# Two-stack network of FFN, delta-rule, latent, differential, cross and mLSTM layers

A Trainium2 kernel in raw Bass, and a series of changes to it. Each change is traced through the code, then its result is given.

Weights arrive as slabs in the five-slot `ring`, and TensorE multiplies them against activations held in SBUF, leaving results in PSUM banks that VectorE or ScalarE read out. The first stack runs `DEPTH` layers of gated FFN, delta rule, latent attention and a second FFN; the second stack runs forgetting, differential, cross and mLSTM layers. VectorE also builds the adaptive modulation, taking 144 blocks through the three-slot `aring` into `sums`, at turns that the table `TURN` sets. Each engine has its own instruction stream, TensorE, ScalarE and VectorE each have their own `Count`, and counted semaphores such as `inputs_for_act`, `functions_for_dve`, `operands_of_dve` and `operands_of_act` order them. Explicit drains order dependent work inside VectorE and ScalarE.

## The inputs

The reference program's inputs, by name, type and shape:

~~~text
x: float32 [1, 256, 1024]
c: float32 [1, 1024]
positions: int32 [1, 256]
ada_w: float32 [2, 1024, 9216]
ada_b: float32 [2, 9216]
norm_ffn1: float32 [2, 1024]
ffn1_w1: float32 [2, 1024, 2816]
ffn1_w3: float32 [2, 1024, 2816]
ffn1_w2: float32 [2, 2816, 1024]
norm_mix: float32 [2, 1024]
w_in: float32 [2, 1024, 6864]
gdn_conv: float32 [2, 4, 3072]
gdn_a_log: float32 [2, 8]
gdn_dt_bias: float32 [2, 8]
gdn_out_gain: float32 [2, 128]
mla_q_lat_gain: float32 [2, 384]
mla_kv_lat_gain: float32 [2, 256]
mla_w_q_up: float32 [2, 384, 1536]
mla_w_kv_up: float32 [2, 256, 2048]
mla_q_norm: float32 [2, 192]
mla_k_norm: float32 [2, 192]
w_branch_a: float32 [2, 1024, 1024]
w_branch_b: float32 [2, 1024, 1024]
w_out: float32 [2, 1024, 1024]
norm_ffn2: float32 [2, 1024]
ffn2_w1: float32 [2, 1024, 2816]
ffn2_w3: float32 [2, 1024, 2816]
ffn2_w2: float32 [2, 2816, 1024]
mem_2: float32 [1, 256, 1024]
mix_norm_2: float32 [2, 1024]
xattn_norm_2: float32 [2, 1024]
mem_norm_2: float32 [2, 1024]
ffn_norm_2: float32 [2, 1024]
attn_w_in_2: float32 [1, 1024, 3080]
attn_fox_bf_2: float32 [1, 8]
diff_lq1_2: float32 [1, 64]
diff_lk1_2: float32 [1, 64]
diff_lq2_2: float32 [1, 64]
diff_lk2_2: float32 [1, 64]
diff_subln_2: float32 [1, 128]
attn_w_out_2: float32 [1, 1024, 1024]
mlstm_w_in_2: float32 [1, 1024, 3080]
mlstm_conv_qk_2: float32 [1, 4, 1024]
mlstm_b_i_2: float32 [1, 4]
mlstm_b_f_2: float32 [1, 4]
mlstm_head_norm_2: float32 [1, 1024]
mlstm_w_out_2: float32 [1, 1024, 1024]
xattn_wq_2: float32 [2, 1024, 1024]
xattn_wkv_2: float32 [2, 1024, 2048]
xattn_wo_2: float32 [2, 1024, 1024]
ffn_w_up_2: float32 [2, 1024, 5632]
ffn_conv_w_2: float32 [2, 3, 5632]
ffn_conv_b_2: float32 [2, 5632]
ffn_w_down_2: float32 [2, 2816, 1024]
final_norm_2: float32 [1024]
~~~

## The kernel

This version passes the check below. Parts that the changes do not touch are left out, as marked.

~~~python
from contextlib import ExitStack
import math
import numpy as np
import concourse.bass as bass
from concourse import mybir
F32 = mybir.dt.float32
I32 = mybir.dt.int32
ALU = mybir.AluOpType
ACT = mybir.ActivationFunctionType
AXX = mybir.AxisListType.X
P = 128
T = 256
D = 1024
KD = D // P
DEPTH = 2
DFF = 2816
NF = DFF // P
EPS = 1e-6
RING = 5
AHEAD = 3
TPS = 16
NEG = -1e30
GH = 8
MH = 8
FH = 8
DH = 4
LH = 4
XH = 4
FILL_NORMS = (28, 20)
FILL_DECAY, FILL_T, FILL_X = 16, 4, 4
FILL_MLA = (12, 24, 20)
XSCALE = 1.0 / 16
LAMBDA_INIT = 0.8 - 0.6 * math.exp(0.0)
SLABS_1 = 33 + 17 + 3 + 8 + 4 + 3 + 2 + 4 + 4 + 33
SLABS_2 = 2 * (9 + 4 + 4 + 16 + 33)
SLABS = DEPTH * SLABS_1 + SLABS_2
ADA = 72
def ada_turns():
    turn = {b: 0 for b in range(16)}
    turn |= {16 + n: 1 + n * 21 // 36 for n in range(36)}
    turn |= {52 + n: 23 + n // 2 for n in range(20)}
    turn |= {72 + n: 33 + n for n in range(12)}
    turn |= {84 + n: SLABS_1 - 33 + n // 2 for n in range(60)}
    return turn
TURN = ada_turns()
_C1 = dict(ada_b=72, norm_ffn1=8, norm_mix=8, norm_ffn2=8, conv=96, a_neg=1, dt=1, out_gain=1,
           q_lat_gain=3, kv_lat_gain=2, qn_nope=1, qn_rope=1, kn_nope=1, kn_rope=1)
_C2 = dict(mix=8, xattn=8, mem=8, ffn=8, cw=3 * 44, cb=44)
_CS = dict(c=8, fox_bf=1, subln=1, mconv=32, b_i=1, b_f=1, head=8, final=8,
           lq1=64, lk1=64, lq2=64, lk2=64)
_CK = dict(ones=128, ident=128, cmask=512, bmask=512, upper=128, levels=7 * 128, rot=128, half=256,
           freq=1)
def columns(table):
    at, out = 0, {}
    for name, n in table.items():
        out[name] = (at, at + n)
        at += n
    return out, at
C1, N1 = columns(_C1)
C2, N2 = columns(_C2)
CS, NS = columns(_CS)
CK, NK = columns(_CK)
EVENTS = ("slab_used", "bank_free", "products_for_dve", "products_for_act", "operands_of_dve", "operands_of_act",
          "inputs_for_act", "functions_for_dve")
class Count:
    def __init__(self):
        self.seen = {n: 0 for n in EVENTS}
    def value(self, name, more=0):
        return self.seen[name] + more
    def next(self, name, n=1):
        self.seen[name] += n
        return self.seen[name]
def build(nc, wstream, astream, crow, xT, memT, pos, par1, par2, pars, const, outT):
    ctx = ExitStack()
    with ctx:
        def sb(name, shape, dt=F32):
            return ctx.enter_context(nc.sbuf_tensor(name, shape, dt))
        def sem(name):
            return ctx.enter_context(nc.semaphore(name))
        ring = sb("ring", [P, RING, TPS * P])
        x = sb("x", [P, KD, T])
        h = sb("h", [P, KD, T])
        sq = sb("sq", [P, KD, T])
        kst = sb("kst", [P, NK])
        p1 = sb("p1", [P, DEPTH, N1])
        p2 = sb("p2", [P, DEPTH, N2])
        psm = sb("psm", [P, NS])
        mods = sb("mods", [P, 72])
        mulc = sb("mulc", [P, 48])
        aring = sb("aring", [P, AHEAD, D])
        condb = sb("condb", [P, D])
        sums = sb("sums", [P, DEPTH * ADA])
        cosT = sb("cosT", [P, T])
        sinT = sb("sinT", [P, T])
        std = sb("std", [P, T])
        ms = sb("ms", [P, T])
        small = sb("small", [P, 256])
        epsc = sb("epsc", [P, 2])
        zero8 = sb("zero8", [P, 8])
        cbuf = sb("cbuf", [P, 2, T + 3])
        arena = sb("arena", [P, 26200])
        psum = ctx.enter_context(nc.psum_tensor("psum", [P, 8, 512], F32))
        def K(name):
            a, b = CK[name]
            return kst[:, a:b]
        ones, ident, upper, rot = K("ones"), K("ident"), K("upper"), K("rot")
        level = [kst[:, CK["levels"][0] + P * s:CK["levels"][0] + P * (s + 1)] for s in range(7)]
        half = [kst[:, CK["half"][0] + P * s:CK["half"][0] + P * (s + 1)] for s in range(2)]
        now = [0]
        def C(name, j=0, n=1):
            a = C1[name][0] + j
            return p1[:, now[0], a:a + n]
        def L2(layer, name, j=0):
            a = C2[name][0] + j
            return p2[:, layer, a:a + 1]
        def S(name, j=0):
            a = CS[name][0] + j
            return psm[:, a:a + 1]
        def area(at, *shape):
            n = int(np.prod(shape))
            v = arena[:, at:at + n]
            if len(shape) == 1:
                return v
            names = "abcd"[:len(shape)]
            kw = {m: s for m, s in zip(names, shape)}
            return v.rearrange(f"p ({' '.join(names)}) -> p {' '.join(names)}", **kw)
        hidden = area(0, NF, T)
        gate4 = area(6144, 4, T)
        qkv = area(0, 24, T)
        zg = area(6144, 8, T)
        gates = area(8192, 16, T)
        lat = area(12288, 6, T)
        ba = area(13824, 2, T)
        TMP = 14336
        posi = area(TMP + 2 * T, T).bitcast(I32)
        MT = area(TMP, 8, P)
        TI = area(TMP + 1024, 8, P)
        TTI = area(TMP + 2048, 8, P)
        XB = area(TMP + 3072, 8, P)
        EBS = [area(TMP + 4096, 8, P), area(TMP + 9216, 8, P)]
        QK = area(TMP + 5120, 8, P)
        DT = area(TMP + 6144, 8, P)
        vtok = area(TMP + 7168, 8, P)
        vn = area(TMP + 8192, 8, P)
        RB = area(TMP + 9216, 4, P)
        ktok = area(TMP + 9728, 4, P)
        SB = area(TMP + 10240, 4, P)
# ... lines 148 to 156 left out
        LB = area(TMP + 6144, 2, 2, 2, T)
        PT = area(TMP + 8192, 2, 2, T)
# ... lines 159 to 169 left out
        GC, BC, NEG_EG = 0, 16, 32
        MX, NM, SM, RC = 64, 72, 80, 88
        FC, EM = 96, 112
        LAM = 128
        def bank(b, n=1, w=512):
            return psum[:, b:b + n, 0:w]
# ... lines 176 to 194 left out
        def col(at, b, n=1):
            return small[:, at + b:at + b + n]
# ... lines 197 to 263 left out
        def _(pe):
            cnt = Count()
            at = [0]
            def slab_wait(i):
                pe.wait_ge(landed[i % RING], 16 * (i // RING + 1))
            def tile_at(slot, t, n=P):
                return ring[:, slot, t * P:t * P + n]
            def fresh():
                pe.wait_ge(bank_free, cnt.value("bank_free"))
            def linear(nt, kt, rhs, event=None, tps=TPS, burst=False):
                fresh()
                left = nt * kt
                t = 0
                job = 0
                for n in range(nt):
                    if n % 2 == 0:
                        if job >= 3 and not burst:
                            pe.wait_ge(bank_free, cnt.value("bank_free", job - 2))
                        job += 1
                    out = psum[:, (job - 1) % 4, (n % 2) * T:(n % 2 + 1) * T]
                    for k in range(kt):
                        if event and n == 0:
                            pe.wait_ge(sems[event], cnt.next(event))
                        if t == 0:
                            slab_wait(at[0])
                        mm = pe.matmul(out, lhsT=tile_at(at[0] % RING, t), rhs=rhs(k), start=k == 0,
                                       stop=k == kt - 1)
                        t += 1
                        left -= 1
                        if t == tps or left == 0:
                            mm.then_inc(slab_used, 1)
                            at[0] += 1
                            t = 0
                cnt.seen["bank_free"] += job
            def pairs(rhs, event):
                cnt.seen[event] += KD
                for s in range(NF):
                    slot = at[0] % RING
                    slab_wait(at[0])
                    if s >= 3:
                        pe.wait_ge(bank_free, cnt.value("bank_free", s - 2))
                    elif s == 0:
                        fresh()
                    for n in range(2):
                        for k in range(KD):
                            if s == 0 and n == 0:
                                pe.wait_ge(sems[event], cnt.value(event, k + 1 - KD))
                            mm = pe.matmul(psum[:, s % 4, n * T:(n + 1) * T],
                                           lhsT=tile_at(slot, n * KD + k), rhs=rhs(k), start=k == 0,
                                           stop=k == KD - 1)
                    mm.then_inc(slab_used, 1)
                    at[0] += 1
                cnt.seen["bank_free"] += NF
            def tokens_out(nslab, lhs):
                fresh()
                for j in range(nslab):
                    slab_wait(at[0])
                    if j >= 3:
                        pe.wait_ge(bank_free, cnt.value("bank_free", j - 2))
                    for t in range(2):
                        for k in range(KD):
                            mm = pe.matmul(psum[:, j % 4, t * T:(t + 1) * T],
                                           lhsT=lhs(k)[:, t * P:(t + 1) * P],
                                           rhs=ring[:, at[0] % RING, k * T:(k + 1) * T], start=k == 0,
                                           stop=k == KD - 1)
                    mm.then_inc(slab_used, 1)
                    at[0] += 1
                cnt.seen["bank_free"] += nslab
            def norm(kt, squared=False, sq=sq):
                if not squared:
                    pe.wait_ge(operands_of_dve, cnt.next("operands_of_dve"))
                for k in range(kt):
                    if squared and k % 2 == 0:
                        pe.wait_ge(operands_of_act, cnt.next("operands_of_act"))
                    mm = pe.matmul(psum[:, 7, 0:T], lhsT=ones, rhs=sq[:, k], start=k == 0, stop=k == kt - 1)
                mm.then_inc(products_for_act, 1)
# ... lines 340 to 344 left out
            def attention(kind):
                units = heads_plan(kind)
                n = len(units)
                for i in range(n + 2):
                    if i < n:
                        for m, (qs, ks) in enumerate(units[i]["maps"]):
                            for t in range(2):
                                for a in range(len(qs)):
                                    mm = pe.matmul(psum[:, i % 2 * 2 + m, t * T:(t + 1) * T],
                                                   lhsT=qs[a][:, t * P:(t + 1) * P], rhs=ks[a],
                                                   start=a == 0, stop=a == len(qs) - 1)
                        mm.then_inc(products_for_dve, 1)
                    if 0 <= i - 1 < n:
                        u = units[i - 1]
                        pe.wait_ge(operands_of_dve, cnt.next("operands_of_dve"))
                        for t in range(2):
                            for k in range(2):
                                if u["causal"] and k > t:
                                    continue
                                mm = pe.transpose(psum[:, 4 + (i - 1) % 2, k * T + t * P:k * T + (t + 1) * P],
                                                  LB[:, (i - 1) % 2, 0, t, k * P:(k + 1) * P], ident)
                        mm.then_inc(products_for_act, 1)
                    if 0 <= i - 2 < n:
                        u = units[i - 2]
                        j = i - 2
                        pe.wait_ge(operands_of_act, cnt.next("operands_of_act"))
                        for d in range(len(u["v"][0])):
                            bk = 6 + (j // 2 % 2 if kind == "fox" else j % 2)
                            out = psum[:, bk, d * T:(d + 1) * T]
                            pe.matmul(out, lhsT=u["v"][0][d], rhs=PT[:, j % 2, 0], start=u["start"],
                                      stop=False, skip_group_check=True)
                            c = P if u["causal"] else 0
                            mm = pe.matmul(out[:, c:T], lhsT=u["v"][1][d], rhs=PT[:, j % 2, 1, c:T],
                                           start=False, stop=u["stop"], skip_group_check=True)
                        if u["out"]:
                            mm.then_inc(products_for_dve, 1)
                pe.wait_ge(operands_of_dve, cnt.next("operands_of_dve"))
# ... lines 382 to 388 left out
            def filler(nt):
                total, base, first = nt * KD, cnt.value("bank_free"), at[0]
                done = [0]
                def fill(tiles):
                    for f in range(done[0], min(done[0] + tiles, total)):
                        job, n, k = f // TPS, f // KD % 2, f % KD
                        if f % TPS == 0:
                            slab_wait(first + job)
                            if job >= 2:
                                pe.wait_ge(bank_free, base + (job - 1))
                        mm = pe.matmul(psum[:, 6 + job % 2, n * T:(n + 1) * T],
                                       lhsT=tile_at((first + job) % RING, f % TPS), rhs=h[:, k], start=k == 0,
# ... lines 401 to 494 left out
            def mla():
# ... lines 496 to 512 left out
                for src in range(2):
                    fill(FILL_MLA[src])
                    pe.wait_ge(operands_of_dve, cnt.next("operands_of_dve"))
                    for i in range(MH):
                        out = psum[:, i // 2, i % 2 * T:(i % 2 + 1) * T]
                        pe.matmul(out, lhsT=ones, rhs=sq[:, i], start=True, stop=False)
                        mm = pe.matmul(out, lhsT=half[i % 2 if src == 0 else 0],
                                       rhs=sq4[:, i // 2 if src == 0 else 0], start=False, stop=True)
                    mm.then_inc(products_for_act, 1)
                fill(FILL_MLA[2])
# ... lines 523 to 528 left out
                fill(8 * KD)
                pe.wait_ge(operands_of_dve, cnt.next("operands_of_dve"))
                attention("mla")
            def cross(layer):
                norm(KD, True)
                linear(8, KD, lambda k: h[:, k], event="operands_of_act")
                norm(KD)
                linear(8, KD, lambda k: memn[:, k], event="operands_of_act")
                tokens_out(4, lambda k: memn[:, k])
                fresh()
                attention("mem")
                linear(8, KD, lambda k: h[:, k])
            pe.wait_ge(inputs_in, 96)
            pe.wait_ge(fills_ready, 1)
            for layer in range(DEPTH):
                norm(KD, layer > 0)
                pairs(lambda k: h[:, k], "operands_of_act")
                linear(8, NF, lambda k: hidden[:, k])
                norm(KD, True)
                linear(34, KD, lambda k: h[:, k], event="operands_of_act")
                fresh()
                delta_rule()
                mla()
                linear(8, KD, lambda k: h[:, k])
                linear(8, KD, lambda k: gates[:, 8 + k])
                norm(KD, True)
                pairs(lambda k: h[:, k], "operands_of_act")
                linear(8, NF, lambda k: hidden[:, k])
            assert at[0] == DEPTH * SLABS_1, at[0]
            norm(KD, True)
            linear(17, KD, lambda k: h[:, k], event="operands_of_act")
            tokens_out(4, lambda k: h[:, k])
            fresh()
            pe.wait_ge(operands_of_dve, cnt.next("operands_of_dve"))
            for t in range(2):
                pe.transpose(psum[:, 5, t * P:(t + 1) * P], fr[:, 0, t * P:(t + 1) * P], ident)
            rows(fr[:, 0], FH, T).then_inc(products_for_dve, 1)
            pe.wait_ge(operands_of_dve, cnt.next("operands_of_dve"))
            attention("fox")
            attention("diff")
            pe.wait_ge(operands_of_dve, cnt.next("operands_of_dve"))
            sum_heads(2, sq)
            linear(8, KD, lambda k: h[:, k], event="operands_of_dve")
            cross(0)
            norm(KD, True)
            pairs(lambda k: h[:, k], "operands_of_act")
            pe.wait_ge(operands_of_dve, cnt.next("operands_of_dve"))
            linear(8, NF, lambda k: hidden[:, k])
            norm(KD, True)
            linear(18, KD, lambda k: h[:, k], event="operands_of_act")
# ... lines 579 to 596 left out
            pe.wait_ge(operands_of_dve, cnt.next("operands_of_dve"))
            linear(8, NF, lambda k: hidden[:, k])
            norm(KD, True)
            assert at[0] == SLABS, at[0]
        @block.scalar
        def _(act):
            cnt = Count()
            E = nc.scalar.activation
            def norm(kt, shift, dst, squared=False):
                if squared:
                    for k in range(0, kt, 2):
                        act.wait_ge(inputs_for_act, cnt.next("inputs_for_act"))
                        E(sq[:, k:k + 2], x[:, k:k + 2], ACT.Square).then_inc(operands_of_act, 1)
                act.wait_ge(products_for_act, cnt.next("products_for_act"))
                E(std[:], psum[:, 7, 0:T], ACT.Ln, bias=epsc[:, 0:1], scale=1.0 / (kt * P))
                E(ms[:], psum[:, 7, 0:T], ACT.Identity, bias=epsc[:, 0:1], scale=1.0 / (kt * P))
                act.drain()
                E(std[:], std[:], ACT.Exp, scale=-0.5).then_inc(functions_for_dve, 1)
                if shift is not None:
                    for k in range(kt):
                        act.wait_ge(inputs_for_act, cnt.next("inputs_for_act"))
                        E(dst[:, k], dst[:, k], ACT.Identity, bias=shift(k)).then_inc(operands_of_act, 1)
            def roots(nb, scale, dst, squares=None):
                squares = rs8b if squares is None else squares
                act.wait_ge(products_for_act, cnt.next("products_for_act"))
                E(dst, psum[:, 0:nb, :], ACT.Ln, bias=epsc[:, 0:1], scale=scale)
                E(ms8.rearrange("p (b a) t -> p b (a t)", a=2)[:, 0:nb], psum[:, 0:nb, :], ACT.Identity,
# ... lines 624 to 626 left out
                act.drain()
                E(squares[:, 0:nb], dst, ACT.Square).then_inc(functions_for_dve, 1)
            rs8b = rs8.rearrange("p (b a) t -> p b (a t)", a=2)
            sq4b = sq[:].rearrange("p (b a) t -> p b (a t)", a=2)
            def in_place(dst, func, event="functions_for_dve", scale=1.0, bias=0.0):
                act.wait_ge(inputs_for_act, cnt.next("inputs_for_act"))
                E(dst, dst, func, scale=scale, bias=bias).then_inc(sems[event], 1)
            def swiglu_gate():
                for s in range(NF):
                    act.wait_ge(slab_used, cnt.next("slab_used"))
                    E(gate4[:, s % 4], psum[:, s % 4, 0:T], ACT.Silu).then_inc(functions_for_dve, 1)
                cnt.seen["slab_used"] += 11
            def attention(kind):
                units = heads_plan(kind)
                n = len(units)
                for i in range(n + 1):
                    if i < n:
                        b = i % 2
                        act.wait_ge(inputs_for_act, cnt.next("inputs_for_act"))
                        for m in range(len(units[i]["maps"])):
                            for t in range(2):
                                src = LB[:, b, m, t]
                                if kind == "mem":
                                    src = psum[:, b * 2, t * T:(t + 1) * T]
                                last = E(LB[:, b, m, t], src, ACT.Exp, bias=col(NM, b * 4 + m * 2 + t),
                                         scale=XSCALE if kind == "mem" else 1.0,
                                         **({} if kind == "mlstm" else
                                            dict(accum_out=col(SM, b * 4 + m * 2 + t))))
                        if kind == "mlstm":
                            last = E(col(EM, b * 2, 2), col(EM, b * 2, 2), ACT.Exp)
                        last.then_inc(functions_for_dve, 1)
                    if 0 <= i - 1 < n:
                        act.wait_ge(products_for_act, cnt.next("products_for_act"))
                        bp = (i - 1) % 2
                        if units[i - 1]["causal"]:
                            E(PT[:, bp, 0], psum[:, 4 + bp, 0:T], ACT.Identity)
                            E(PT[:, bp, 1, P:T], psum[:, 4 + bp, T + P:2 * T], ACT.Identity
                              ).then_inc(operands_of_act, 1)
                        else:
                            E(PT[:, bp].rearrange("p a t -> p (a t)"), psum[:, 4 + bp], ACT.Identity
                              ).then_inc(operands_of_act, 1)
            def softplus_tail(v, w):
                act.wait_ge(inputs_for_act, cnt.next("inputs_for_act"))
                E(w, v, ACT.Abs)
                act.drain()
                E(w, w, ACT.Exp, scale=-1.0)
                act.drain()
                E(w, w, ACT.Ln, bias=1.0).then_inc(functions_for_dve, 1)
            def conv_silu(n):
                for s in range(n):
                    act.wait_ge(inputs_for_act, cnt.next("inputs_for_act"))
                    E(qkv[:, 2 * s:2 * s + 2], qkv[:, 2 * s:2 * s + 2], ACT.Silu
                      ).then_inc(functions_for_dve, 1)
            def gelu_gates(layer):
                a = C2["cb"][0]
                for s in range(NF):
                    act.wait_ge(inputs_for_act, cnt.next("inputs_for_act"))
                    E(gate4[:, 0], gate4[:, 0], ACT.Gelu_apprx_tanh, bias=p2[:, layer, a + s:a + s + 1]
                      ).then_inc(functions_for_dve, 1)
            def cross(layer):
                norm(KD, zeros, h, True)
                norm(KD, zeros, memn)
                attention("mem")
            def zeros(k):
                return zero8[:, k:k + 1]
            act.wait_ge(cond_in, 16)
            E(condb[:], condb[:], ACT.Silu).then_inc(functions_for_dve, 1)
            act.wait_ge(inputs_in, 96)
            act.wait_ge(fills_ready, 1)
            a = C1["a_neg"][0]
            E(p1[:, :, a:a + 1], p1[:, :, a:a + 1], ACT.Exp)
            for layer in range(DEPTH):
                norm(KD, lambda k: mods[:, k:k + 1], h, layer > 0)
                if layer == 0:
                    act.wait_ge(inputs_for_act, cnt.next("inputs_for_act"))
                    E(cosT[:], cosT[:], ACT.Sin)
                    E(sinT[:], sinT[:], ACT.Sin).then_inc(functions_for_dve, 1)
                swiglu_gate()
                norm(KD, lambda k: mods[:, 24 + k:25 + k], h, True)
                conv_silu(12)
                softplus_tail(ba[:, 1], std[:])
                in_place(ba[:, 0], ACT.Sigmoid)
                in_place(zg, ACT.Silu)
                cnt.seen["slab_used"] += 17 + 3 + 8
                roots(4, 1.0, sq4b)
                roots(4, 1.0, sq4b)
                in_place(small[:, NEG_EG:NEG_EG + 16], ACT.Exp)
                for g in range(2):
                    act.wait_ge(inputs_for_act, cnt.next("inputs_for_act"))
                    E(DT, DT, ACT.Exp)
                    E(eg, sq4b[:, :, P:T], ACT.Exp).then_inc(functions_for_dve, 1)
                    for s in range(1, 7):
                        act.wait_ge(products_for_act, cnt.next("products_for_act"))
                        E(XB.rearrange("p (b a) t -> p b (a t)", a=4), psum[:, 0:2, :], ACT.Identity
                          ).then_inc(operands_of_act, 1)
                in_place(gates, ACT.Sigmoid)
                roots(4, 1.0 / P, sq4b)
                cnt.seen["slab_used"] += 4
                norm(3, None, None)
                norm(2, None, None)
                cnt.seen["slab_used"] += 5
                roots(4, 1.0 / 192, rs8b, sq4b)
                roots(4, 1.0 / 192, rs8b, sq4b)
                attention("mla")
                cnt.seen["slab_used"] += 8
                norm(KD, lambda k: mods[:, 48 + k:49 + k], h, True)
                swiglu_gate()
            norm(KD, zeros, h, True)
            softplus_tail(fr[:, 0], fr[:, 1])
            attention("fox")
            act.wait_ge(inputs_for_act, cnt.next("inputs_for_act"))
            E(col(LAM, 0, 2), col(LAM, 0, 2), ACT.Exp).then_inc(functions_for_dve, 1)
            attention("diff")
            roots(2, 1.0 / P, sq4b[:, 0:2])
            cross(0)
            norm(KD, zeros, h, True)
            gelu_gates(0)
            norm(KD, zeros, h, True)
            conv_silu(4)
            softplus_tail(fr[:, 1], std[:])
            in_place(og, ACT.Sigmoid)
            attention("mlstm")
            roots(2, 1.0 / 256, sq4b[:, 0:2])
            cross(1)
            norm(KD, zeros, h, True)
            gelu_gates(1)
            norm(KD, None, None, True)
        @block.vector
        def _(dve):
            cnt = Count()
            V = nc.vector
            D = dve.drain
            TS, TT, STT = V.tensor_scalar, V.tensor_tensor, V.scalar_tensor_tensor
            blocks = [0]
            def flat(v):
                return v.rearrange("p a t -> p (a t)")
            def inverse_root(r=None, m=None, rr=None, events=1):
                r = std[:] if r is None else r
                m = ms[:] if m is None else m
                if events:
                    dve.wait_ge(functions_for_dve, cnt.next("functions_for_dve", events))
                if rr is None:
                    TT(m, m, r, ALU.mult)
# ... lines 770 to 774 left out
                D()
            def norm(src, kt, gain, dst, shifted=True, squared=False):
                if not squared:
                    D()
                    TT(sq[:, 0:kt], src[:, 0:kt], src[:, 0:kt], ALU.mult).then_inc(operands_of_dve, 1)
                inverse_root()
                for k in range(kt):
                    STT(out=dst[:, k], in0=src[:, k], scalar=gain(k), in1=std[:], op0=ALU.mult,
                           op1=ALU.mult).then_inc(sems["inputs_for_act" if shifted else "operands_of_dve"], 1)
            def jobs(nt, kt, tps=TPS, per=2):
                for j in range((nt + per - 1) // per):
                    n = min(per, nt - per * j)
                    last = (per * j + n) * kt - 1
                    dve.wait_ge(slab_used, cnt.value("slab_used", last // tps + 1))
                    yield per * j, n, psum[:, j % 4, 0:n * T].rearrange("p (a t) -> p a t", a=n)
                cnt.seen["slab_used"] += (nt * kt + tps - 1) // tps
            def copy_out(nt, kt, dst, tps=TPS):
                for n0, n, b in jobs(nt, kt, tps):
                    V.tensor_copy(dst(n0, n), b).then_inc(bank_free, 1)
            def residual(nt_kt, gcol, squares=True, turn=None):
                D()
                for n0, n, b in jobs(KD, nt_kt):
                    if gcol is None:
                        last = TT(x[:, n0:n0 + n], x[:, n0:n0 + n], b, ALU.add)
                    else:
                        for a in range(n):
                            last = STT(out=x[:, n0 + a], in0=b[:, a], scalar=mulc[:, gcol + n0 + a:gcol + n0 + a + 1],
                                       in1=x[:, n0 + a], op0=ALU.mult, op1=ALU.add)
                    last.then_inc(bank_free, 1)
                    if squares:
                        D().then_inc(inputs_for_act, 1)
                    if turn is not None and n0 < KD - 2:
                        ada_sums(turn + (n0 + 2) * nt_kt // TPS)
                D()
            def ada_sums(turn):
                while blocks[0] < DEPTH * ADA and TURN[blocks[0]] <= turn:
                    b = blocks[0]
                    dve.wait_ge(ada_landed[b % AHEAD], 16 * (b // AHEAD + 1))
                    w = aring[:, b % AHEAD]
                    STT(out=w, in0=w, scalar=1.0, in1=condb[:], op0=ALU.mult, op1=ALU.mult,
                        accum_out=sums[:, b:b + 1]).then_inc(ada_used, 1)
                    blocks[0] += 1
            def swiglu(turn):
                for s in range(NF):
                    dve.wait_ge(functions_for_dve, cnt.next("functions_for_dve"))
                    cnt.next("slab_used")
                    TT(hidden[:, s], gate4[:, s % 4], psum[:, s % 4, T:2 * T], ALU.mult).then_inc(bank_free, 1)
                    ada_sums(turn + s)
            def modulation(layer, n):
                D()
                a = C1["ada_b"][0]
                lo, hi = 24 * n, 24 * n + 16
                TT(mods[:, lo:hi], sums[:, layer * ADA + lo:layer * ADA + hi], p1[:, layer, a + lo:a + hi], ALU.add)
                D()
                a = C1[("norm_ffn1", "norm_mix", "norm_ffn2")[n]][0]
                STT(out=mulc[:, 8 * n:8 * n + 8], in0=mods[:, lo + 8:lo + 16], scalar=1.0,
                    in1=p1[:, layer, a:a + 8], op0=ALU.add, op1=ALU.mult)
                D()
            def gains(layer, n):
                D()
                a = C1["ada_b"][0]
                lo, hi = 24 * n + 16, 24 * n + 24
                TT(mods[:, lo:hi], sums[:, layer * ADA + lo:layer * ADA + hi], p1[:, layer, a + lo:a + hi], ALU.add)
                D()
                TS(mulc[:, 24 + 8 * n:32 + 8 * n], mods[:, lo:hi], 1.0, 1.0 if n == 1 else 0.5, ALU.add, ALU.mult)
                D()
            def conv_taps(dst, src, taps):
                nt = len(taps)
                first = 4 - nt
                for a in range(2):
                    TS(dst[a], src[:, a, first:first + T], taps[0](a), None, ALU.mult)
                for j in range(1, nt):
                    D()
                    for a in range(2):
                        last = STT(out=dst[a], in0=src[:, a, first + j:first + j + T], scalar=taps[j](a),
                                   in1=dst[a], op0=ALU.mult, op1=ALU.add)
                return last
            def conv_layer(n, tap, dst, turn=None):
                for n0, _, b in jobs(2 * n, KD):
                    V.tensor_copy(cbuf[:, :, 3:3 + T], b).then_inc(bank_free, 1)
                    D()
                    conv_taps([dst[:, n0], dst[:, n0 + 1]], cbuf,
                                               [lambda a, j=j: tap(j, n0 + a) for j in range(4)]).then_inc(inputs_for_act, 1)
                    D()
                    if turn is not None:
                        ada_sums(turn + n0 // 2)
            def attention(kind, scale):
                units = heads_plan(kind)
# ... lines 863 to 898 left out
                def normalise(i):
                    b = i % 2
                    nm = len(units[i]["maps"])
                    dve.wait_ge(functions_for_dve, cnt.next("functions_for_dve"))
                    sm, rc = col(SM, b * 4, 2 * nm), col(RC, b * 4, 2 * nm)
                    if kind == "mlstm":
# ... lines 905 to 944 left out
            def scaled(dst, src, scalar, r):
                return STT(out=dst, in0=src, scalar=scalar, in1=r, op0=ALU.mult, op1=ALU.mult)
# ... lines 947 to 955 left out
            def delta_rule():
                U8 = upper.unsqueeze(1).broadcast_to((P, 8, P))
                I8 = ident.unsqueeze(1).broadcast_to((P, 8, P))
                def lev(s):
                    return level[s].unsqueeze(1).broadcast_to((P, 8, P))
# ... lines 961 to 990 left out
                V.tensor_copy(small[:, NEG_EG:NEG_EG + 16], small[:, 0:16]).then_inc(inputs_for_act, 1)
                dve.wait_ge(functions_for_dve, cnt.next("functions_for_dve"))
                TS(small[:, NEG_EG:NEG_EG + 16], small[:, NEG_EG:NEG_EG + 16], -1.0, None, ALU.mult)
                D().then_inc(operands_of_dve, 1)
                rows = sq[:].rearrange("p (j e) t -> p j (e t)", e=2)
                for g in range(2):
# ... lines 997 to 1003 left out
                    last.then_inc(inputs_for_act, 1)
                    dve.wait_ge(functions_for_dve, cnt.next("functions_for_dve"))
                    TT(DT, DT, U8, ALU.mult)
                    TT(qe, qkv[:, 4 * g:4 * g + 4, P:T], eg, ALU.mult)
# ... lines 1008 to 1070 left out
                D().then_inc(inputs_for_act, 1)
                TT(sq[:], qkv[:, 0:8], qkv[:, 0:8], ALU.mult).then_inc(operands_of_dve, 1)
                TT(sq4[:, 0:3], lat[:, 0:3], lat[:, 0:3], ALU.mult).then_inc(operands_of_dve, 1)
                inverse_root(events=3)
# ... lines 1075 to 1148 left out
            def conv_ffn(layer):
                norm(x, KD, lambda k: L2(layer, "ffn", k), h, squared=True)
                for s in range(NF):
                    dve.wait_ge(slab_used, cnt.next("slab_used"))
                    V.tensor_copy(cbuf[:, :, 3:3 + T],
# ... lines 1154 to 1160 left out
                    D()
                    dve.wait_ge(functions_for_dve, cnt.next("functions_for_dve"))
                    STT(out=hidden[:, s], in0=gate4[:, 1], scalar=par("cb", 22), in1=gate4[:, 0], op0=ALU.add,
                        op1=ALU.mult)
                D().then_inc(operands_of_dve, 1)
                residual(NF, None)
            def angles():
                ang = area(TMP, T)
                V.tensor_copy(ang, posi)
                D()
                TS(ang, ang, kst[:, CK["freq"][0]:CK["freq"][1]], None, ALU.mult)
                D()
                magic = 12582912.0
                c1 = 6.28125
                c2 = float(np.float32(2 * math.pi - c1))
                c3 = 2 * math.pi - c1 - c2
                turns = area(TMP + T, T)
                for dst, shift in ((cosT, 0.25), (sinT, 0.0)):
                    TS(turns, ang, 1.0 / (2 * math.pi), shift, ALU.mult, ALU.add)
                    D()
                    TS(turns, turns, magic, None, ALU.add)
                    D()
                    TS(turns, turns, magic, None, ALU.subtract)
                    D()
                    STT(out=dst[:], in0=turns, scalar=-c1, in1=ang, op0=ALU.mult, op1=ALU.add)
                    for c in (c2, c3):
                        D()
                        STT(out=dst[:], in0=turns, scalar=-c, in1=dst[:], op0=ALU.mult, op1=ALU.add)
                    D()
                    TS(dst[:], dst[:], shift * 2 * math.pi, 3.1415925, ALU.add, ALU.min)
                    D()
                    TS(dst[:], dst[:], -3.1415925, None, ALU.max)
                    D()
                D().then_inc(inputs_for_act, 1)
            dve.wait_ge(functions_for_dve, cnt.next("functions_for_dve"))
            V.memset(small[:], 0.0)
            ada_sums(0)
            dve.wait_ge(inputs_in, 96)
            dve.wait_ge(fills_ready, 1)
            for layer in range(DEPTH):
                base = layer * SLABS_1
                now[0] = layer
                modulation(layer, 0)
                norm(x, KD, lambda k: mulc[:, k:k + 1], h, squared=layer > 0)
                if layer == 0:
                    angles()
                    dve.wait_ge(functions_for_dve, cnt.next("functions_for_dve"))
                swiglu(base)
                gains(layer, 0)
                modulation(layer, 1)
                gains(layer, 1)
                residual(NF, 24, turn=base + 22)
                norm(x, KD, lambda k: mulc[:, 8 + k:9 + k], h, squared=True)
                ada_sums(base + 33)
                modulation(layer, 2)
                gains(layer, 2)
                conv_layer(12, lambda j, n: C("conv", 24 * j + n), qkv, turn=base + 33)
                for n0, n, b in ((n0 + 24, n, b) for n0, n, b in jobs(10, KD)):
                    if n0 < 32:
                        V.tensor_copy(zg[:, n0 - 24:n0 - 22], b).then_inc(bank_free, 1)
                    else:
                        V.tensor_copy(ba[:, 0], b[:, 0])
                        TS(ba[:, 1], b[:, 1], C("dt"), None, ALU.add).then_inc(bank_free, 1)
                D()
                D().then_inc(inputs_for_act, 1)
                D().then_inc(inputs_for_act, 1)
                D().then_inc(inputs_for_act, 1)
                dve.wait_ge(functions_for_dve, cnt.next("functions_for_dve", 12 + 3))
                delta_rule()
                mla()
                for n0, n, b in jobs(8, KD):
                    v = gates[:, 8 + n0:8 + n0 + n]
                    TT(v, v, b, ALU.mult)
                    D()
                    TT(v, v, gates[:, n0:n0 + n], ALU.add).then_inc(bank_free, 1)
                residual(KD, 32)
                norm(x, KD, lambda k: mulc[:, 16 + k:17 + k], h, squared=True)
                swiglu(base + SLABS_1 - 33)
                residual(NF, 40, turn=base + SLABS_1 - 11)
                ada_sums(base + SLABS_1)
            D().then_inc(first_stack_done, 1)
            norm(x, KD, lambda k: L2(0, "mix", k), h, squared=True)
            V.memset(kz, 0.0)
            V.memset(va, 0.0)
            D()
            for n0, n, b in jobs(17, KD):
                if n0 < 8:
                    V.tensor_copy(qa[:, n0:n0 + n], b).then_inc(bank_free, 1)
                elif n0 < 16:
                    for a in range(2):
                        k2 = 2 * (n0 - 8 + a)
                        V.tensor_copy(kz[0:64, k2], b[0:64, a])
                        last = V.tensor_copy(kz[64:128, k2 + 1], b[64:128, a])
                    last.then_inc(bank_free, 1)
                else:
                    TS(fr[:, 0], b[:, 0], S("fox_bf"), None, ALU.add).then_inc(bank_free, 1)
            D().then_inc(inputs_for_act, 1)
            for n0, n, b in jobs(8, KD):
# ... lines 1259 to 1264 left out
                last.then_inc(bank_free, 1)
            dve.wait_ge(functions_for_dve, cnt.next("functions_for_dve"))
            STT(out=fr[:, 0], in0=fr[:, 0], scalar=0.0, in1=fr[:, 1], op0=ALU.min, op1=ALU.subtract)
            D()
# ... lines 1269 to 1285 left out
            D().then_inc(inputs_for_act, 1)
            dve.wait_ge(functions_for_dve, cnt.next("functions_for_dve"))
            TT(col(LAM, 2), col(LAM, 0), col(LAM, 1), ALU.subtract)
            D()
# ... lines 1290 to 1317 left out
            for n0, n, b in jobs(8, KD):
                V.tensor_copy(xv[:, :, n0 * P:n0 * P + T], b).then_inc(bank_free, 1)
            dve.wait_ge(functions_for_dve, cnt.next("functions_for_dve", 4 + 2))
            STT(out=fr[:, 1], in0=fr[:, 1], scalar=0.0, in1=std[:], op0=ALU.min, op1=ALU.subtract)
            D()
# ... lines 1323 to 1364 left out
def pair_slabs(a, b):
    return slabs_of(np.stack([weight_tiles(a), weight_tiles(b)], 1))
# ... lines 1367 to 1434 left out
    def spread(v):
        return np.broadcast_to(np.asarray(v).reshape(1, -1), (P, np.asarray(v).size))
# ... lines 1437 to 1441 left out
    def act_layout(v):
        return np.asarray(v)[0].reshape(T, KD, P).transpose(2, 1, 0)
# ... lines 1444 to 1468 left out
def kernel(**inputs):
# ... lines 1470 to 1473 left out
    aps = {k: nc.dram_tensor(k, v.shape, mybir.dt.from_np(v.dtype), kind="ExternalInput").ap()
           for k, v in arrays.items()}
    out = nc.dram_tensor("outT", (P, KD, T), F32, kind="ExternalOutput").ap()
# ... lines 1477 to 1481 left out
~~~

## The check

Each version is built for the chip and then run in the instruction-level simulator with its race detector on. The run must end, and the outputs must be finite and agree with the reference within bounds. A version can fail by a data race (a PSUM bank conflict among them), a semaphore race, a deadlock, NaN or inf, wrong values, a read of memory that it has not written, or a refusal by the build. The simulator fills memory that was never written with NaN and refuses most reads of bytes that still belong to an earlier tile.

## Change 1, to the kernel above

~~~diff
--- before.py
+++ after.py
@@ -83,6 +83,7 @@
         sq = sb("sq", [P, KD, T])
         kst = sb("kst", [P, NK])
         p1 = sb("p1", [P, DEPTH, N1])
+        p1c = sb("p1c", [P, N1])
         p2 = sb("p2", [P, DEPTH, N2])
         psm = sb("psm", [P, NS])
         mods = sb("mods", [P, 72])
@@ -106,10 +107,9 @@
         ones, ident, upper, rot = K("ones"), K("ident"), K("upper"), K("rot")
         level = [kst[:, CK["levels"][0] + P * s:CK["levels"][0] + P * (s + 1)] for s in range(7)]
         half = [kst[:, CK["half"][0] + P * s:CK["half"][0] + P * (s + 1)] for s in range(2)]
-        now = [0]
-        def C(name, j=0, n=1):
+        def C(name, j=0):
             a = C1[name][0] + j
-            return p1[:, now[0], a:a + n]
+            return p1c[:, a:a + 1]
         def L2(layer, name, j=0):
             a = C2[name][0] + j
             return p2[:, layer, a:a + 1]
@@ -541,7 +541,7 @@
             pe.wait_ge(inputs_in, 96)
             pe.wait_ge(fills_ready, 1)
             for layer in range(DEPTH):
-                norm(KD, layer > 0)
+                norm(KD)
                 pairs(lambda k: h[:, k], "operands_of_act")
                 linear(8, NF, lambda k: hidden[:, k])
                 norm(KD, True)
@@ -555,7 +555,7 @@
                 pairs(lambda k: h[:, k], "operands_of_act")
                 linear(8, NF, lambda k: hidden[:, k])
             assert at[0] == DEPTH * SLABS_1, at[0]
-            norm(KD, True)
+            norm(KD)
             linear(17, KD, lambda k: h[:, k], event="operands_of_act")
             tokens_out(4, lambda k: h[:, k])
             fresh()
@@ -693,10 +693,10 @@
             E(condb[:], condb[:], ACT.Silu).then_inc(functions_for_dve, 1)
             act.wait_ge(inputs_in, 96)
             act.wait_ge(fills_ready, 1)
-            a = C1["a_neg"][0]
-            E(p1[:, :, a:a + 1], p1[:, :, a:a + 1], ACT.Exp)
             for layer in range(DEPTH):
-                norm(KD, lambda k: mods[:, k:k + 1], h, layer > 0)
+                act.wait_ge(inputs_for_act, cnt.next("inputs_for_act"))
+                E(C("a_neg"), C("a_neg"), ACT.Exp).then_inc(functions_for_dve, 1)
+                norm(KD, lambda k: mods[:, k:k + 1], h)
                 if layer == 0:
                     act.wait_ge(inputs_for_act, cnt.next("inputs_for_act"))
                     E(cosT[:], cosT[:], ACT.Sin)
@@ -731,7 +731,7 @@
                 cnt.seen["slab_used"] += 8
                 norm(KD, lambda k: mods[:, 48 + k:49 + k], h, True)
                 swiglu_gate()
-            norm(KD, zeros, h, True)
+            norm(KD, zeros, h)
             softplus_tail(fr[:, 0], fr[:, 1])
             attention("fox")
             act.wait_ge(inputs_for_act, cnt.next("inputs_for_act"))
@@ -834,7 +834,7 @@
                 D()
                 a = C1["ada_b"][0]
                 lo, hi = 24 * n + 16, 24 * n + 24
-                TT(mods[:, lo:hi], sums[:, layer * ADA + lo:layer * ADA + hi], p1[:, layer, a + lo:a + hi], ALU.add)
+                TT(mods[:, lo:hi], sums[:, layer * ADA + lo:layer * ADA + hi], p1c[:, a + lo:a + hi], ALU.add)
                 D()
                 TS(mulc[:, 24 + 8 * n:32 + 8 * n], mods[:, lo:hi], 1.0, 1.0 if n == 1 else 0.5, ALU.add, ALU.mult)
                 D()
@@ -1199,21 +1199,22 @@
             dve.wait_ge(fills_ready, 1)
             for layer in range(DEPTH):
                 base = layer * SLABS_1
-                now[0] = layer
+                D()
+                V.tensor_copy(p1c[:], p1[:, layer]).then_inc(inputs_for_act, 1)
+                dve.wait_ge(functions_for_dve, cnt.next("functions_for_dve"))
                 modulation(layer, 0)
-                norm(x, KD, lambda k: mulc[:, k:k + 1], h, squared=layer > 0)
+                norm(x, KD, lambda k: mulc[:, k:k + 1], h)
                 if layer == 0:
                     angles()
                     dve.wait_ge(functions_for_dve, cnt.next("functions_for_dve"))
                 swiglu(base)
                 gains(layer, 0)
-                modulation(layer, 1)
-                gains(layer, 1)
                 residual(NF, 24, turn=base + 22)
+                ada_sums(base + 33)
+                for n in (1, 2):
+                    modulation(layer, n)
+                    gains(layer, n)
                 norm(x, KD, lambda k: mulc[:, 8 + k:9 + k], h, squared=True)
-                ada_sums(base + 33)
-                modulation(layer, 2)
-                gains(layer, 2)
                 conv_layer(12, lambda j, n: C("conv", 24 * j + n), qkv, turn=base + 33)
                 for n0, n, b in ((n0 + 24, n, b) for n0, n, b in jobs(10, KD)):
                     if n0 < 32:
@@ -1236,10 +1237,10 @@
                 residual(KD, 32)
                 norm(x, KD, lambda k: mulc[:, 16 + k:17 + k], h, squared=True)
                 swiglu(base + SLABS_1 - 33)
-                residual(NF, 40, turn=base + SLABS_1 - 11)
+                residual(NF, 40, squares=False, turn=base + SLABS_1 - 11)
                 ada_sums(base + SLABS_1)
             D().then_inc(first_stack_done, 1)
-            norm(x, KD, lambda k: L2(0, "mix", k), h, squared=True)
+            norm(x, KD, lambda k: L2(0, "mix", k), h)
             V.memset(kz, 0.0)
             V.memset(va, 0.0)
             D()
~~~

The change copies each layer's parameters into a new buffer `p1c`, exponentiates `a_neg` there, puts the last two modulations and `ada_sums` between the first residual and the norm after it, and lets VectorE square for the first norm of every layer and of the second stack. Two things are to be checked: whether every wait on `inputs_for_act`, `functions_for_dve` and `operands_of_dve` has its matching increment, and whether `sums` is complete for each `modulation` and `gains`.

Per layer, `V.tensor_copy(p1c[:], p1[:, layer])` adds one to `inputs_for_act` for ScalarE's one new wait, and the Exp on `C("a_neg")` adds one to `functions_for_dve` for VectorE's one new wait. The copy stands before VectorE's wait, so neither engine holds the other. `squares=False` removes four increments of `inputs_for_act`, one per pair of eight chunks; ScalarE's squared branch loses its four waits and four increments of `operands_of_act`, and TensorE its four waits on those. Instead the `sq` product adds one to `operands_of_dve` for the one wait in `norm(KD)`. All three engines change the same norms, so every wait keeps its increment.

`modulation(0, 0)` reads `sums[:, 0:16]`, whose blocks have turn 0 and enter in `ada_sums(0)`. `gains(0, 0)` ends at block 23, turn 5, and `swiglu(0)` reaches turn 21. Block 71 has turn 32, so `ada_sums(base + 33)` completes layer 0 before the two moved modulations. Block 143 has turn 107, and layer 0's last residual calls turn 108, so layer 1 finds all 72 of its sums. Each reader opens with `D()`.

Verdict: it passes the check.

Result: the version passed the check.

## Change 2, to the kernel above

~~~diff
--- before.py
+++ after.py
@@ -693,10 +693,10 @@
             E(condb[:], condb[:], ACT.Silu).then_inc(functions_for_dve, 1)
             act.wait_ge(inputs_in, 96)
             act.wait_ge(fills_ready, 1)
-            a = C1["a_neg"][0]
-            E(p1[:, :, a:a + 1], p1[:, :, a:a + 1], ACT.Exp)
             for layer in range(DEPTH):
-                norm(KD, lambda k: mods[:, k:k + 1], h, layer > 0)
+                act.wait_ge(inputs_for_act, cnt.next("inputs_for_act"))
+                E(C("a_neg"), C("a_neg"), ACT.Exp).then_inc(functions_for_dve, 1)
+                norm(KD, lambda k: mods[:, k:k + 1], h)
                 if layer == 0:
                     act.wait_ge(inputs_for_act, cnt.next("inputs_for_act"))
                     E(cosT[:], cosT[:], ACT.Sin)
~~~

The change moves the ScalarE exponential of `a_neg` into the layer loop, behind a wait on `inputs_for_act` and with an increment of `functions_for_dve`, and drops the squared form from that loop's first norm. Two things are to be checked: whether the three engines agree on the counts of `inputs_for_act`, `functions_for_dve` and `operands_of_act`, and whether `C("a_neg")` names the current layer's column when ScalarE's code is built.

VectorE's opening wait takes `functions_for_dve` at 1, from the Silu of `condb`. It then runs `ada_sums(0)`, `modulation(0, 0)` and the `sq` product, none of which increments `inputs_for_act`. Its first such increment is on the STT loop of `norm`, behind `inverse_root()`, which waits for `functions_for_dve` at 2. ScalarE's second increment of that semaphore is now the one on the Exp, and the Exp stands behind a wait for `inputs_for_act` at 1.

So ScalarE waits for 1 with 0 given, and VectorE waits for 2 with 1 given, each for an increment behind the other's wait. TensorE gets through its first norm on `operands_of_dve` and stops in `pairs` on `operands_of_act` at 1, which ScalarE's shifts would add. The circle closes in layer 0.

`now[0] = layer` stands only in VectorE's function. ScalarE's loop never moves the index, so both passes name one layer's column: it would be exponentiated twice and the other never. Layer 1's norm is also still squared on TensorE and VectorE. Both faults lie behind the circle.

Verdict: it deadlocks.

Result: the version deadlocked.

~~~text
DeadlockException: Deadlock detected!
simulate(): machine quiescent with 45 timeline(s) still parked — deadlock:
  core 0 I-10350: parked on SemWait { wait: SyncWait { sync_type: semaphore, id: 107, ant_name: Some("functions_for_dve"), wait_mode: sem_ge_imm, wait_value: Some(2), wait_reg: None }, receive_overhead_ns: 7 }
  core 0 I-10351: parked on DeviceAcquire { device: Engine { engine: DVE, component: WAIT_STAGE }, role: OTHER, parts: DeviceParts { mask: 65535, mode: 0 } }
  core 0 I-1057: parked on SemWait { wait: SyncWait { sync_type: semaphore, id: 122, ant_name: Some("first_stack_done"), wait_mode: sem_ge_imm, wait_value: Some(1), wait_reg: None }, receive_overhead_ns: 8 }
  core 0 I-1074: parked on DeviceAcquire { device: Engine { engine: PE, component: WAIT_STAGE }, role: OTHER, parts: DeviceParts { mask: 65535, mode: 0 } }
[cut]
~~~

## Change 3, on top of change 1

~~~diff
--- before.py
+++ after.py
@@ -824,11 +824,11 @@
                 D()
                 a = C1["ada_b"][0]
                 lo, hi = 24 * n, 24 * n + 16
-                TT(mods[:, lo:hi], sums[:, layer * ADA + lo:layer * ADA + hi], p1[:, layer, a + lo:a + hi], ALU.add)
+                TT(mods[:, lo:hi], sums[:, layer * ADA + lo:layer * ADA + hi], p1c[:, a + lo:a + hi], ALU.add)
                 D()
                 a = C1[("norm_ffn1", "norm_mix", "norm_ffn2")[n]][0]
                 STT(out=mulc[:, 8 * n:8 * n + 8], in0=mods[:, lo + 8:lo + 16], scalar=1.0,
-                    in1=p1[:, layer, a:a + 8], op0=ALU.add, op1=ALU.mult)
+                    in1=p1c[:, a:a + 8], op0=ALU.add, op1=ALU.mult)
                 D()
             def gains(layer, n):
                 D()
~~~

The change makes `modulation` read its `ada_b` and norm columns from `p1c` instead of from `p1[:, layer]`. Two things are to be checked: whether the copy of the current layer into `p1c` has landed before each `modulation` reads it and stays until the last, and whether the `a_neg` exponential leaves the columns that `modulation` reads untouched.

In each layer VectorE issues `D()`, then `V.tensor_copy(p1c[:], p1[:, layer]).then_inc(inputs_for_act, 1)`, then waits on `functions_for_dve`. The increment that this wait needs is the one on ScalarE's Exp on `C("a_neg")`, which itself waits for the copy's increment. The Trainium skill's page "PSUM — Partial Sum Buffer" states that an increment attached to an engine instruction fires on its completion, so the copy has landed when `modulation(layer, 0)` starts. The other two calls of `modulation` follow the residual in the same iteration, and the next write of the whole buffer is the next iteration's copy, behind another `D()`. The contents therefore stay for all three reads.

By `_C1`, `ada_b` takes columns 0 to 71, the three norms 72 to 95 and `conv` 96 to 191, so `a_neg` is column 192 alone. `modulation` reads `ada_b` from `24 * n` for 16 columns, at most up to column 63, and eight columns of one norm, at most up to column 95. The in-place Exp touches none of them, so the operands equal those in `p1[:, layer]`.

Verdict: it passes the check.

Result: the version passed the check.

## Change 4, to the kernel above

~~~diff
--- before.py
+++ after.py
@@ -693,10 +693,10 @@
             E(condb[:], condb[:], ACT.Silu).then_inc(functions_for_dve, 1)
             act.wait_ge(inputs_in, 96)
             act.wait_ge(fills_ready, 1)
-            a = C1["a_neg"][0]
-            E(p1[:, :, a:a + 1], p1[:, :, a:a + 1], ACT.Exp)
             for layer in range(DEPTH):
-                norm(KD, lambda k: mods[:, k:k + 1], h, layer > 0)
+                act.wait_ge(inputs_for_act, cnt.next("inputs_for_act"))
+                E(C("a_neg"), C("a_neg"), ACT.Exp).then_inc(functions_for_dve, 1)
+                norm(KD, lambda k: mods[:, k:k + 1], h)
                 if layer == 0:
                     act.wait_ge(inputs_for_act, cnt.next("inputs_for_act"))
                     E(cosT[:], cosT[:], ACT.Sin)
@@ -731,7 +731,7 @@
                 cnt.seen["slab_used"] += 8
                 norm(KD, lambda k: mods[:, 48 + k:49 + k], h, True)
                 swiglu_gate()
-            norm(KD, zeros, h, True)
+            norm(KD, zeros, h)
             softplus_tail(fr[:, 0], fr[:, 1])
             attention("fox")
             act.wait_ge(inputs_for_act, cnt.next("inputs_for_act"))
~~~

The change moves ScalarE's `a_neg` exponential into the layer loop with a wait and an increment of its own, and drops the squared form from ScalarE's first norm of each layer and of the second stack. Two things are to be checked: whether each norm takes the same form on TensorE, ScalarE and VectorE, and whether VectorE's code has a partner for the new `inputs_for_act` wait and `functions_for_dve` increment.

In layer 0 the first norm is unsquared on all three engines, since TensorE and VectorE still test `layer > 0`. In layer 1 those two take the squared form, TensorE waiting four times on `operands_of_act`, while ScalarE now emits no squares. At the second stack TensorE has `norm(KD, True)` and VectorE `squared=True`, against ScalarE's `norm(KD, zeros, h)`. The forms disagree twice, but both places come after layer 0.

ScalarE's new wait asks for `inputs_for_act` at 1 before anything else in the loop. VectorE's code has no added increment: its first one is on the STT loop in `norm`, behind `inverse_root()`. That call waits for `functions_for_dve` at 2; the Silu of `condb` gave 1, and the second is the increment on the Exp behind ScalarE's wait.

ScalarE therefore holds the increment that VectorE needs, and VectorE the one that ScalarE needs. TensorE consumes its one `operands_of_dve`, then waits in `pairs` for `operands_of_act` at 1, which ScalarE's later shifts would supply. None of the three can move, already in layer 0.

Verdict: it deadlocks.

Result: the version deadlocked.

~~~text
DeadlockException: Deadlock detected!
simulate(): machine quiescent with 45 timeline(s) still parked — deadlock:
  core 0 I-10342: parked on SemWait { wait: SyncWait { sync_type: semaphore, id: 107, ant_name: Some("functions_for_dve"), wait_mode: sem_ge_imm, wait_value: Some(2), wait_reg: None }, receive_overhead_ns: 7 }
  core 0 I-10343: parked on DeviceAcquire { device: Engine { engine: DVE, component: WAIT_STAGE }, role: OTHER, parts: DeviceParts { mask: 65535, mode: 0 } }
  core 0 I-1057: parked on SemWait { wait: SyncWait { sync_type: semaphore, id: 122, ant_name: Some("first_stack_done"), wait_mode: sem_ge_imm, wait_value: Some(1), wait_reg: None }, receive_overhead_ns: 8 }
  core 0 I-1074: parked on DeviceAcquire { device: Engine { engine: PE, component: WAIT_STAGE }, role: OTHER, parts: DeviceParts { mask: 65535, mode: 0 } }
[cut]
~~~

## Change 5, on top of change 3

~~~diff
--- before.py
+++ after.py
@@ -107,9 +107,10 @@
         ones, ident, upper, rot = K("ones"), K("ident"), K("upper"), K("rot")
         level = [kst[:, CK["levels"][0] + P * s:CK["levels"][0] + P * (s + 1)] for s in range(7)]
         half = [kst[:, CK["half"][0] + P * s:CK["half"][0] + P * (s + 1)] for s in range(2)]
-        def C(name, j=0):
+        now = [0]
+        def C(name, j=0, n=1):
             a = C1[name][0] + j
-            return p1c[:, a:a + 1]
+            return p1[:, now[0], a:a + n]
         def L2(layer, name, j=0):
             a = C2[name][0] + j
             return p2[:, layer, a:a + 1]
~~~

The change makes `C` return columns of `p1` at index `now[0]` again instead of columns of `p1c`, and restores the list `now` with the value 0. Two things are to be checked: whether `now[0]` equals the current layer at every call of `C`, and whether each layer's `a_neg` column is exponentiated exactly once before VectorE uses it.

`now = [0]` is set once. In the version it starts from, VectorE's loop opens with `D()` and the copy into `p1c`; no `now[0] = layer` stands there, and the diff adds none. `C` therefore returns `p1[:, 0, a:a + n]` in both layers. In layer 1, `conv_layer(12, lambda j, n: C("conv", 24 * j + n), ...)` takes its 96 tap columns from layer 0, and `TS(ba[:, 1], b[:, 1], C("dt"), None, ALU.add)` adds layer 0's `dt`. The index equals the current layer only in layer 0.

ScalarE's loop runs `E(C("a_neg"), C("a_neg"), ACT.Exp)` once per layer, in place, now on column 192 of `p1[:, 0]` both times. Layer 0 sees one exponential. Before layer 1 the same column is exponentiated again, and layer 1's own column stays raw.

No count changes and each `C` column still has shape [P, 1], so nothing stops the run. `modulation` and `gains` still read the right layer through `p1c`. Layer 1's convolution and decay parameters are another layer's, and the output is wrong.

Verdict: it gives wrong values.

Result: the version gave wrong values.

~~~text
output 0 (1, 256, 1024): relative error 1.286e+00 (under 2e-2 is asked for); farthest at (0, 240, 278): -10.299215316772461 for 9.477136611938477
~~~
